# A change to a kernel

A Trainium2 kernel in Tile. Each change is traced through the code before it is run; then its result is given, and at the end why.

## The inputs

From the reference program:

~~~python
D_MODEL = 1024
BATCH = 1
SEQ = 512
DEPTH = 2
N_MIXERS = 2
N_A_LAYERS = (DEPTH + 1) // 2
N_B_LAYERS = DEPTH // 2
HG_EXPAND = 128
HG_HEADS = D_MODEL // HG_EXPAND
HG_KDIM = HG_EXPAND
HG_VDIM = D_MODEL // HG_HEADS
HG_CHUNK = 32
ATT_HEAD_DIM = 128
ATT_HEADS = D_MODEL // ATT_HEAD_DIM
DILATED_GROUPS = ((128, 1), (512, 4), (2048, 16))
N_GROUPS = len(DILATED_GROUPS)
ATT_QKV_COLS = N_GROUPS * 3 * ATT_HEADS * ATT_HEAD_DIM
ROPE_THETA = 500000.0
ROPE_DIM = ATT_HEAD_DIM // 4
D_FF = -(-(8 * D_MODEL) // (3 * 256)) * 256
NORM_EPS = 1e-6
kernel_name = 'hybrid_hgrn2_dilated_attn_block'
_drawn_inputs = setup_inputs
def setup_inputs(seed: int = 0) -> dict:
    key = jax.random.key(seed)
    ks = jax.random.split(key, 16)
    D = D_MODEL
    nrm = jax.random.normal
    x = nrm(ks[0], (BATCH, SEQ, D), jnp.float32)
    c = nrm(ks[1], (BATCH, D), jnp.float32)
    offset = jax.random.randint(ks[2], (BATCH, 1), 0, 1024, dtype=jnp.int32)
    positions = offset + jnp.arange(SEQ, dtype=jnp.int32)[None, :]
    ada_w = nrm(ks[3], (DEPTH, D, 6 * D), jnp.float32) * (0.5 * D ** -0.5)
    ada_b = nrm(ks[4], (DEPTH, 6 * D), jnp.float32) * 0.02
    norm_g = 1.0 + 0.05 * nrm(ks[5], (DEPTH, 4, D), jnp.float32)
    hgrn_w_in = nrm(ks[6], (N_A_LAYERS, D, 4 * D), jnp.float32) * D ** -0.5
    hgrn_lower_bounds = 1.0 + 0.5 * nrm(ks[7], (N_A_LAYERS, D), jnp.float32)
    hgrn_norm_g = 1.0 + 0.05 * nrm(ks[8], (N_A_LAYERS, D), jnp.float32)
    hgrn_w_out = nrm(ks[9], (N_A_LAYERS, D, D), jnp.float32) * D ** -0.5
    attn_w_in = nrm(ks[10], (N_B_LAYERS, D, ATT_QKV_COLS), jnp.float32) * D ** -0.5
    attn_w_out = nrm(ks[11], (N_B_LAYERS, D, D), jnp.float32) * D ** -0.5
    ffn_w_in = nrm(ks[12], (DEPTH, D, 2 * D_FF), jnp.float32) * D ** -0.5
    ffn_w_out = nrm(ks[13], (DEPTH, D_FF, D), jnp.float32) * D_FF ** -0.5
    return {'x': x, 'c': c, 'positions': positions, 'ada_w': ada_w, 'ada_b': ada_b,
            'norm_g': norm_g, 'hgrn_w_in': hgrn_w_in, 'hgrn_lower_bounds': hgrn_lower_bounds,
            'hgrn_norm_g': hgrn_norm_g, 'hgrn_w_out': hgrn_w_out, 'attn_w_in': attn_w_in,
            'attn_w_out': attn_w_out, 'ffn_w_in': ffn_w_in, 'ffn_w_out': ffn_w_out}
def setup_inputs(seed=0):
    import zlib
    import numpy as np
    out = dict(_drawn_inputs(seed))
    spreads = {}
    factors = {}
    for name, (base, spread) in spreads.items():
        noise = np.random.default_rng([zlib.crc32(name.encode()), seed]).standard_normal(out[name].shape)
        drawn = base * np.exp(spread * noise) if base else spread * noise
        out[name] = jnp.asarray(drawn.astype(out[name].dtype))
    for name, factor in factors.items():
        out[name] = (out[name] * factor).astype(out[name].dtype)
    return out
~~~

## The kernel

This version passes the check below. Parts that the changes do not touch are left out, as marked.

~~~python
from contextlib import ExitStack
import heapq
import numpy as np
import concourse.bass as bass
import concourse.tile as tile
from concourse import mybir
from concourse.masks import make_identity
F32 = mybir.dt.float32
F32R = mybir.dt.float32r
I32 = mybir.dt.int32
AF = mybir.ActivationFunctionType
OP = mybir.AluOpType
P = 128
S = 512
D = 1024
KT = D // P
NT = S // P
DFF = 2816
NF = DFF // P
# ... lines 20 to 22 left out
ORDERED = {mybir.EngineType.PE, mybir.EngineType.Activation, mybir.EngineType.DVE, mybir.EngineType.Pool}
# ... lines 24 to 31 left out
class Stream:
    def __init__(self, nc, pool, items, raws, parts):
        self.nc, self.pool, self.items, self.raws, self.parts = nc, pool, items, raws, parts
        self.loaded = 0
        self.done = 0
        self.raw = {}
        self.ready = []
        self.wpos = [i for i, it in enumerate(items) if it[0] == "w"]
        self.taken = 0
# ... lines 41 to 45 left out
        t = self.pool.tile([P, 2048], F32, name=f"raw{i}", tag="raw", bufs=self.raws)
# ... lines 47 to 59 left out
        self.raw[i] = t
    def fill(self, most=99):
        real = lambda i: self.items[i][1] is not None
        while self.loaded < len(self.items) and sum(map(real, range(self.done, self.loaded))) + real(self.loaded) <= self.raws:
            if most == 0:
                return
            most -= 1
            self._load(self.loaded)
            self.loaded += 1
# ... lines 69 to 83 left out
    def pieces(self, n, flat=False):
        i = self.done
        t = self.raw.pop(i)
        hi, lo = self.places(i)
        self.ready.append((hi, lo))
        self.done += 1
        rows = 1 if flat else KT
        size = 2048 // rows // n
        cut = lambda a, k: a.rearrange("p (k c) -> p k c", k=rows)[:, :, k * size:(k + 1) * size]
        def pair(k):
            return (lambda: self.nc.scalar.copy(cut(hi, k), cut(t, k)),
                    lambda: self.nc.vector.tensor_sub(cut(lo, k), cut(t, k), cut(hi, k).bitcast(F32)))
        return [pair(k) for k in range(n)]
# ... lines 97 to 101 left out
    def places(self, i, first=0):
# ... lines 103 to 107 left out
    def take(self, ahead=None):
        ahead = self.parts - 1 if ahead is None else ahead
        k = min(self.taken + ahead, len(self.wpos) - 1)
        stop = next((i for i in range(self.done, len(self.items)) if self.items[i][0] in WHOLE), len(self.items))
        self.process_to(min(self.wpos[k] + 1, stop))
        if k == len(self.wpos) - 1:
            self.process_to(stop)
        self.taken += 1
        return self.ready.pop(0)
class Plan:
    LATE = {"PE": 0.55, "DMA": 0.3}
    def __init__(self):
        self.tasks, self.names, self.seq = [], {}, {}
    def add(self, eng, cost, fn=None, r=(), w=(), goal=None, late=None, urgent=False, other=None):
        t = dict(id=len(self.tasks), eng=eng, cost=cost, fn=fn, goal=goal, urgent=urgent, other=other,
                 late=self.LATE.get(eng, 0.08) if late is None else late, deps=set(), outs=[])
        for keys, writes in ((r, False), (w, True)):
            for key in keys:
                base, sub = key[:2], key[2:]
                n = self.names.setdefault(base, {"made": None, "subs": {}})
                if n["made"] is not None:
                    t["deps"].add(n["made"])
                s = n["subs"].setdefault(sub, [None, []])
                if s[0] is not None:
                    t["deps"].add(s[0])
                if writes:
                    t["deps"].update(s[1])
                    n["subs"][sub] = [t["id"], []]
                else:
                    s[1].append(t["id"])
        t["deps"].discard(t["id"])
        self.tasks.append(t)
        return t["id"]
    def place(self, tag, bufs, make):
        k = self.seq[tag] = self.seq.get(tag, -1) + 1
        base = (tag, k % bufs)
        n = self.names.setdefault(base, {"made": None, "subs": {}})
        t = self.add(None, 0.0, None, w=[("order", tag)])
        deps = self.tasks[t]["deps"]
        for last, readers in n["subs"].values():
            deps.update(readers + ([] if last is None else [last]))
        if n["made"] is not None:
            deps.add(n["made"])
        self.names[base] = {"made": t, "subs": {}}
        box = []
        self.tasks[t]["fn"] = lambda e: box.append(make())
        return Place(base, box)
    def run(self):
# ... lines 156 to 164 left out
        left = {t["id"]: len(t["deps"]) for t in ts}
        ready, free, wait, done, now = {}, {}, {}, [], 0.0
        events = []
        def finish(t, at):
            for o in t["outs"]:
                u = ts[o]
                late = 0.0 if u["eng"] == t["eng"] else t["late"]
# ... lines 172 to 176 left out
        def enter(t):
            wait.setdefault(t["eng"], []).append(t["id"])
            if t["other"]:
                wait.setdefault(t["other"][0], []).append(t["id"])
# ... lines 181 to 185 left out
        while events:
            now = heapq.heappop(events)
            moved = True
            while moved:
                moved = False
                for eng in list(wait):
                    able = [i for i in wait[eng] if ready[i] <= now + 1e-9]
# ... lines 193 to 195 left out
                    for i in able:
                        soon = [u for u in wait[eng] if now + 1e-9 < ready[u] < now + ts[i]["cost"] - 0.15 and ts[u]["urgent"]
# ... lines 198 to 203 left out
                    wait[t["eng"]].remove(i)
# ... lines 205 to 228 left out
class Fillers:
    def __init__(self):
        self.at = {}
        self.n = 0
    def add(self, when, fn):
        self.at.setdefault(max(when, self.n), []).append(fn)
    def tick(self):
        for fn in self.at.pop(self.n, []):
            fn()
        self.n += 1
# ... lines 239 to 241 left out
def block_kernel(tc, x, c, positions, ada_w, ada_b, norm_g, hgrn_w_in, lower, hgrn_norm_g, hgrn_w_out,
# ... lines 243 to 249 left out
    with ExitStack() as ctx:
        ctx.enter_context(tc.tile_pool(name="shift", bufs=1, side="right")).tile([P, 16], F32, name="shift_r")
# ... lines 252 to 255 left out
        uid = [0]
        def bank(tag):
            uid[0] += 1
            return psum.tile([P, 512], F32, name=f"ps_{tag}{uid[0]}", tag=tag, bufs={"mm": 4, "a": 2, "b": 2}[tag])
        def fresh(p, shape, tag, bufs=1, dt=F32):
            uid[0] += 1
            return p.tile(shape, dt, name=f"{tag}{uid[0]}", tag=tag, bufs=bufs)
# ... lines 263 to 291 left out
        gates = {}
# ... lines 293 to 353 left out
        def row_fin(l, v, hf):
            def run(raw):
# ... lines 356 to 359 left out
                if by_pe(l, v):
                    b = bank("b")
# ... lines 362 to 373 left out
        def ada_seq(*vecs):
            res, last = [], None
            for l, v in vecs:
                for hf in range(2):
                    res.append([ada_item(l, v, hf, 0)])
                    res.append(([fin_item(*last)] if last else []) + [ada_item(l, v, hf, 1)])
                    last = (l, v, hf)
            return res + [[], [fin_item(*last)]]
# ... lines 382 to 389 left out
        def weave(ws, others, first, every=1):
            res, o, n = [], list(others), 0
            for i, w in enumerate(ws):
                res.append(w)
                while i >= first + n * every and o:
                    res += o.pop(0)
                    n += 1
            return res + [i for g in o for i in g]
        items = []
        W = hgrn_w_in[0]
        hg = []
        for p in range(4):
            hg += [win(W, D + p * 256), win(W, p * 256)]
            if p:
                hg.append(win(W, 3 * D + (p - 1) * 256))
        hg.append(win(W, 3 * D + 3 * 256))
        hg_o = [wtok(hgrn_w_out[0], kq, hf * 512) for hf in range(2) for kq in range(2)]
        PLAIN = (3, 2)
        def ffn_ws(l):
            a, w = [], ffn_w_in[l]
            for j in range(PLAIN[l]):
                a += [win(w, j * 256), win(w, DFF + j * 256)]
            for f in range(2 * PLAIN[l], NF):
# ... lines 413 to 423 stand in the diff
        AW = attn_w_in[0]
        def av(g, hf):
            return [wtok(AW, kq, (g * 3 + 2) * D + hf * 512) for kq in range(2)]
        by_seven = lambda g: g > 0
        def aqk(g, hd):
            w = [AW[:, (g * 3 + k) * D + hd * P:(g * 3 + k) * D + (hd + 1) * P].rearrange("(k p) n -> p k n", p=P) for k in range(2)]
            return ("quarters", (w[1], w[0])) if by_seven(g) else ("w", tuple(w))
        order, at = [], []
        def values(hf, gs):
            for g in gs:
                order.append(("v", g, hf))
                at.extend([("half", w[1]) for w in av(g, hf)])
        def pairs(hd, gs=range(3)):
            for g in gs:
                order.append(("qk", g, hd))
                at.append(aqk(g, hd))
        def woven(others, every):
            items.extend(weave(at, others, 0, every))
            at.clear()
        for hf in range(2):
            at += av(0, hf)
        pairs(0, (0, 1))
        values(0, (1, 2))
        woven([], 1)
        late = ada_seq((1, 2), (1, 3))
# ... lines 449 to 451 left out
        woven(late[:6], 2)
        values(1, (1, 2))
# ... lines 454 to 456 left out
        woven(late[6:], 2)
        items += [wtok(attn_w_out[0], kq, hf * 512) for hf in range(2) for kq in range(2)]
        f1a, f1b = ffn_ws(1)
        items += f1a + weave(f1b[:9], ada_seq((1, 5)), 0) + f1b[9:]
        st = Stream(nc, wp, items, 2, 3)
        fl = Fillers()
        uh = base.tile([P, KT, S], F32R, name="uh")
        ul = base.tile([P, KT, S], F32R, name="ul")
        def split(hi, lo, src):
            act.copy(hi, src)
            dve.tensor_sub(lo, src, hi.bitcast(F32))
        def three(ps, ah, al, bh, bl, start, stop, part=False):
            pe.matmul(ps, ah, bh, start=start, stop=False, skip_group_check=part)
            pe.matmul(ps, ah, bl, start=False, stop=False, skip_group_check=part)
            pe.matmul(ps, al, bh, start=False, stop=stop, skip_group_check=part)
        def block(whi, wlo, c0, width, ps=None, tok=slice(0, S), kts=range(KT), u=(uh, ul)):
            ps = bank("mm") if ps is None else ps
            for kt in kts:
                a = kt * width + c0
                three(ps[:, tok], whi[:, a:a + P], wlo[:, a:a + P], u[0][:, kt, tok], u[1][:, kt, tok], kt == 0, kt == KT - 1)
# ... lines 477 to 483 left out
        class Turn:
# ... lines 485 to 499 left out
            def gated(self, t, k):
                self.yg[t, k] = fresh(self.pl, [P, 512], "yg", 6)
                dve.tensor_mul(self.yg[t, k], self.y[k][t], self.gate[:, k * 512:(k + 1) * 512])
# ... lines 503 to 525 left out
            def flip(self, t, banks):
                self.b[t] = banks
                for kt in range(KT):
# ... lines 529 to 538 left out
                        act.activation(u[:, k], src, AF.Identity, bias=B, scale=A)
                    else:
                        dve.tensor_scalar(u[:, k], src, A, B, op0=OP.mult, op1=OP.add)
            def hi_of(self, t, q):
                act.copy(uh[:, q * 4:q * 4 + 4, t * P:(t + 1) * P], self.u[t, q])
            def lo_of(self, t, q, sub):
                q4, tok = slice(q * 4, q * 4 + 4), slice(t * P, (t + 1) * P)
                sub.tensor_sub(ul[:, q4, tok], self.u[t, q], uh[:, q4, tok].bitcast(F32))
            def parts_of(self, t, q, sub=pool):
                self.hi_of(t, q)
# ... lines 549 to 571 stand in the diff
                three(y, oh[kt][:, tok], ol[kt][:, tok], w[0][:, c], w[1][:, c], kt == 0, kt == KT - 1)
            def mm(t, kts):
                if t not in y1:
# ... lines 575 to 622 stand in the diff
            n.sq_y(1, 0)
            n.gated(1, 0)
            n.sq_y(2, 0)
            n.upds(0)
            n.sq_y(3, 0)
            n.gated(2, 0)
            n.r_h(0)
            hi_a()
            n.xn(0)
            mm(1, range(8))
# ... lines 633 to 639 left out
            mm(2, range(4))
            n.flip(0, [bank("b"), bank("b")])
# ... lines 642 to 648 left out
            st.fill()
            mm(3, range(4))
            (hi_a, lo_a), (hi_b, lo_b) = st.pieces(2)
            mm(2, range(4, 6))
            n.flip(1, [bank("b"), bank("b")])
# ... lines 654 to 656 left out
            mm(2, range(6, 8))
# ... lines 658 to 666 left out
            mm(3, range(4, 8))
# ... lines 668 to 703 left out
            tok = slice(256, S)
# ... lines 705 to 742 left out
        def token_sums(th, tl, room, uh=uh, ul=ul):
# ... lines 744 to 751 left out
            def cut():
                for k in (3, 0, 2, 1):
                    act.copy(th[:, k], t[k])
                    dve.tensor_sub(tl[:, k], t[k], th[:, k].bitcast(F32))
            return cut
        def seven_products(fs, mid, seeded, spare, th, tl):
# ... lines 758 to 763 left out
            def shift():
# ... lines 765 to 872 left out
        def ffn(l, first, close, nxt, side):
            turns.close()
            close()
            with ExitStack() as fx:
# ... lines 877 to 880 left out
                with ExitStack() as qx:
# ... lines 882 to 887 left out
                    for j in range(PLAIN[l]):
# ... lines 889 to 898 left out
                        if j == 0:
                            cut = token_sums(th, tl, midt[:, NF - 8:])
# ... lines 901 to 907 left out
                roll = fx.enter_context(tc.tile_pool(name=f"roll{l}", bufs=1, side=bass.opposite_side(side)))
                y0 = [bank("mm") for _ in range(NT)]
                y1 = [bank("a"), bank("b"), bank("a"), bank("b")]
                parts = {}
                def part(f):
                    oh, ol = fresh(roll, [P, S], "oh", 5, F32R), fresh(roll, [P, S], "ol", 5, F32R)
# ... lines 914 to 918 left out
                def prods(t, f, w, k, halves=(0, 1)):
                    oh, ol = parts[f]
                    tok = slice(t * P, (t + 1) * P)
                    for n in halves:
                        a = slice(k * D + n * 512, k * D + (n + 1) * 512)
                        three((y0, y1)[n][t], oh[:, tok], ol[:, tok], w[0][:, a], w[1][:, a], f == 0, f == NF - 1)
                for j in range(NJ - 2):
                    if j == 2 and l == 0:
                        with tc.tile_pool(name="angles", bufs=1, side=bass.opposite_side(side)) as rp:
# ... lines 928 to 934 left out
                ws = [st.take(), st.take(1)]
# ... lines 936 to 939 left out
                def mm(t, ks=range(4)):
                    for k in ks:
                        prods(t, NF - 4 + k, ws[k // 2], k % 2)
# ... lines 943 to 1032 left out
        vp = hx.enter_context(tc.tile_pool(name="h_v", bufs=1))
        v_tok = vp.tile([P, NT, D], F32, name="v_tok")
        first, vraw, vhi, vlo = {}, {}, {}, {}
# ... lines 1036 to 1112 left out
        def u_hi(e, tok=slice(0, S)):
            act.activation(uh[:, e, tok], xnT[:, e, tok], AF.Identity, bias=cols[:, 0, e:e + 1], scale=cols[:, 1, e:e + 1])
        def u_lo(e, sub, tok=slice(0, S)):
# ... lines 1116 to 1129 left out
        def v_pass(e, which, hf, t):
            tok = slice(t * P, (t + 1) * P)
# ... lines 1132 to 1144 left out
        early, late = slice(0, 256), slice(256, S)
# ... lines 1146 to 1149 left out
        with tc.manual_schedule(engines=ORDERED):
# ... lines 1151 to 1274 left out
        otp = hx.enter_context(tc.tile_pool(name="h_ot", bufs=1))
        oT = heads_of(otp)
        cx = hx.enter_context(ExitStack())
# ... lines 1278 to 1285 left out
        def tok_proj(done):
            ws = [st.take(), st.take(1)]
            for t in range(NT):
                ps = bank("mm")
                tok = slice(t * P, (t + 1) * P)
# ... lines 1291 to 1388 left out
        def core_d(g):
            hd = g["hd"]
            tb = bank("a")
            for b in range(NT):
                pe.transpose(tb[:, b * P:(b + 1) * P], g["on"][:, b * P:(b + 1) * P], ident)
            act.activation(oT[hd], tb, AF.Copy, scale=hng[:, hd:hd + 1])
        def gate_pair(p):
            whi, wlo = st.take()
            for k in range(2):
                ps = block(whi, wlo, k * P, 256)
                sg = fresh(qp, [P, S], "Q", 2)
                act.activation(sg, ps, AF.Sigmoid)
                dve.tensor_mul(sg, sg, ps)
                fl.add(fl.n + (2 if p < 3 else 4),
                       lambda hd=2 * p + k, sg=sg: dve.tensor_mul(oT[hd], oT[hd], sg))
                fl.tick()
# ... lines 1405 to 1408 left out
        for p in range(4):
            tiles = []
            whi, wlo = st.take()
            for k in range(2):
                ps = block(whi, wlo, k * P, 256)
                T = fresh(sb, [P, S], "T", 3)
                K = fresh(sc, [P, S], "K", 2)
                act.activation(T, ps, AF.Sigmoid)
                act.activation(K, ps, AF.Sigmoid, scale=-1.0)
                tiles.append([T, K])
                fl.tick()
            whi, wlo = st.take()
            for k in range(2):
                ps = block(whi, wlo, k * P, 256)
                Q = fresh(qp, [P, S], "Q", 2)
                act.activation(Q, ps, AF.Sigmoid)
                dve.tensor_mul(Q, Q, ps)
                tiles[k].append(Q)
                if k == 1:
                    for i in range(2):
                        n = fl.n + i
                        g = {}
                        fl.add(n, lambda g=g, a=(2 * p + i, *tiles[i]): g.update(head_prep(*a)))
                        fl.add(n + LAG, lambda g=g: core_a(g))
                        fl.add(n + LAG + 1, lambda g=g: core_b(g))
                        fl.add(n + LAG + 2, lambda g=g: core_c(g))
                        fl.add(n + LAG + 3, lambda g=g: core_d(g))
                fl.tick()
            if p:
                gate_pair(p - 1)
# ... lines 1439 to 1445 stand in the diff
        scr = dpool.tile([NH, 2, S, 2], F32, name="scr")
        h_away = dpool.tile([NT, P, D], F32, name="h_away")
        back = lambda t: lambda: act.dma_start(h[:, t], h_away[t])
        heads = {}
        def open_attention():
            ctx.enter_context(hx)
            otp = hx.enter_context(tc.tile_pool(name="a_ot", bufs=1))
            oT.extend(heads_of(otp))
            store.append(otp)
            hx.enter_context(cx)
            vp = cx.enter_context(tc.tile_pool(name="a_v", bufs=1))
            V.extend(vp.tile([P, NT, 512], F32, name=f"V{g}") for g in range(3))
            banks = {}
            def v_prod(ws, t, kts):
                if t not in banks:
                    banks[t] = bank("mm")
                tok = slice(t * P, (t + 1) * P)
                for kt in kts:
                    w = slice((kt % 4) * 512, (kt % 4 + 1) * 512)
                    three(banks[t], uh[:, kt, tok], ul[:, kt, tok], ws[kt // 4][0][:, w], ws[kt // 4][1][:, w],
                          kt == 0, kt == KT - 1)
                if kts[-1] == KT - 1:
                    act.copy(V[0][:, t], banks[t])
            return v_prod
        ffn(0, first, h0.close, ((1, 0), open_attention), "right")
# ... lines 1471 to 1477 left out
        ap = cx.enter_context(tc.tile_pool(name="a_core", bufs=1))
        mkx = cx.enter_context(ExitStack())
        mk = mkx.enter_context(tc.tile_pool(name="a_short", bufs=1))
        maskN = mk.tile([P, 256], F32, name="maskN")
        maskR = mk.tile([P, 256], F32, name="maskR")
        upx = cx.enter_context(ExitStack())
        up = upx.enter_context(tc.tile_pool(name="a_u", bufs=1))
        up.tile([P, 96], F32, name="pad")
        apart = [up.tile([P, KT, S], F32R, name=f"apart{k}") for k in range(2)]
        for kt in range(KT):
# ... lines 1488 to 1495 left out
        for m in (maskN, maskR):
            sl = slice(P, 256) if m is maskN else slice(0, P)
# ... lines 1498 to 1530 left out
        def scores(hd, g):
# ... lines 1532 to 1542 left out
            if g == 0:
                PN, sN, nN = st_["PN"], st_["sN"], st_["nN"]
# ... lines 1545 to 1562 left out
            else:
                PR, mR = st_["PR"], st_["mR"]
# ... lines 1565 to 1597 left out
        def merge_r(hd):
            st_ = heads[hd]
            wR = weights_of(st_["sR"], st_["oR"])
            for r in range(NT):
                dve.tensor_scalar(st_["PR"][:, r], st_["PR"][:, r], wR[:, r:r + 1], None, op0=OP.mult)
        def merge_n(hd):
            st_ = heads[hd]
            wN = weights_of(st_["sN"], st_["oN"])
            for t in range(NT):
                lo = 0 if t else P
                dve.tensor_scalar(st_["PN"][:, t, lo:256], st_["PN"][:, t, lo:256], wN[:, t:t + 1], None, op0=OP.mult)
        def flip(src, ts, half):
# ... lines 1610 to 1613 left out
            pt = h[:, 3, flip_no[0] % 2 * 512:flip_no[0] % 2 * 512 + 512]
# ... lines 1615 to 1620 left out
        def flips_r(hd):
            st_ = heads[hd]
            st_["p1"] = flip(st_["PR"], range(4), 0)
            st_["p2"] = flip(st_["PR"], range(4), 1)
        def flips_n(hd):
            st_ = heads[hd]
            st_["p0"] = flip(st_["PN"], range(1, 4), 0)
            st_["pn"] = flip(st_["PN"], range(4), 1)
        def pv_r(hd):
            st_ = heads[hd]
            hs = slice((hd % 4) * P, (hd % 4 + 1) * P)
            b = bank("b")
            for r in range(NT):
                sl = slice(r * P, (r + 1) * P)
                pe.matmul(b[:, sl], V[1][:, r, hs], st_["p1"][:, sl], start=True, stop=False)
                pe.matmul(b[:, sl], V[2][:, r, hs], st_["p2"][:, sl], start=False, stop=True)
            act.copy(L4(oT[hd]), V4(b))
        def pv_n(hd):
            st_ = heads.pop(hd)
            hs = slice((hd % 4) * P, (hd % 4 + 1) * P)
            b = bank("b")
            for t in range(NT):
                sl = slice(t * P, (t + 1) * P)
                pe.matmul(b[:, sl], V[0][:, t, hs], st_["pn"][:, sl], start=True, stop=t == 0)
                if t:
                    pe.matmul(b[:, sl], V[0][:, t - 1, hs], st_["p0"][:, sl], start=False, stop=True)
            dve.tensor_add(oT[hd], oT[hd], b)
        plan = Plan()
        ticks, clock = Fillers(), [0.0]
        at_item, places_of = [st.done], {}
        ready_first = list(range(len(st.ready)))
# ... lines 1652 to 1656 left out
        mm_of = lambda tag="mm": plan.place(tag, 4 if tag == "mm" else 2, lambda: bank(tag))
        slot = lambda tag, bufs, shape, pl: plan.place(tag, bufs, lambda: fresh(pl, shape, tag, bufs))
        def PE(cost, fn, r=(), w=()):
            plan.add("PE", cost, lambda e: fn(), r, w, goal=clock[0])
            clock[0] += cost
        def ACT(cost, fn, r=(), w=(), **k):
            plan.add("ACT", cost, lambda e: fn(), r, w, **k)
        def DVE(cost, fn, r=(), w=(), **k):
            plan.add("DVE", cost, lambda e: fn(), r, w, **k)
        def POOL(cost, fn, r=(), w=(), **k):
            plan.add("POOL", cost, lambda e: fn(), r, w, **k)
        def COPY(fn, r=(), w=()):
            plan.add("SP", 0.1, lambda e: fn(), r, w, late=2.4)
        def load_next():
            def make():
                while st.items[st.loaded][1] is None:
                    st.raw[st.loaded] = None
                    st.loaded += 1
                st._load(st.loaded)
                st.loaded += 1
                return st.raw[st.loaded - 1]
            p = plan.place("raw", 2, make)
            plan.add("DMA", 3.4, None, w=[p()], late=2.2)
            queue.append(p)
        queue = []
        for i in range(st.done, st.loaded):
            if st.items[i][1] is not None:
# ... lines 1684 to 1690 stand in the diff
                raw = queue.pop(0)
                if kq[0] == 0:
                    acc_of[l, v, hf] = plan.place("acc", 2, acc_place)
                a = acc_of[l, v, hf]
                for k in range(4):
                    def chunk(k=k):
                        r, sc = V4(raw.t)[:, k], cond[:, kq[0] * 4 + k:kq[0] * 4 + k + 1]
                        if kq[0] * 4 + k == 0:
                            dve.tensor_scalar(a.t, r, sc, None, op0=OP.mult)
                        else:
                            dve.scalar_tensor_tensor(a.t, r, sc, a.t, op0=OP.mult, op1=OP.add)
                    DVE(0.68, chunk, [raw()], [a()])
                if kq[0] == 1:
                    POOL(3.3, lambda: pool.partition_all_reduce(a.t, a.t, P, bass.bass_isa.ReduceOp.add), w=[a()])
                done_with_raw()
                return
            a = acc_of.pop((l, v, hf))
            if kind == "do":
                col = ("col", (l, v, hf))
                for k in range(4):
                    c = l * 4 + v - (1 if v > 2 else 0)
                    DVE(0.36, lambda k=k: to_col(cols[:, c, hf * 4 + k:hf * 4 + k + 1], a.t, k), [a()], [col + (k,)])
                DVE(0.3, lambda: col_done(l, v, slice(hf * 4, hf * 4 + 4)), [col + (k,) for k in range(4)])
                return
            raw = queue.pop(0)
            if hf == 0:
                gates[l, v] = plan.place("gate", 1, lambda: fresh(base, [P, D], "gate", 1))
            place = gates[l, v]
            half_of = lambda: place.t[:, hf * 512:(hf + 1) * 512]
            DVE(0.65, lambda: dve.tensor_add(half_of(), a.t, raw.t[:, 0:512]), [a(), raw()], [place(hf)])
            DVE(0.7, lambda: dve.scalar_tensor_tensor(half_of(), half_of(), 1.0, raw.t[:, 512:D], op0=OP.add, op1=OP.mult),
                [raw()], [place(hf)])
            done_with_raw()
        def next_weights():
            while True:
                item = st.items[at_item[0]]
                at_item[0] += 1
                if item[0] in ("w", "quarters", "half"):
                    return queue.pop(0)
                condition(item)
        def split_place(first):
            return plan.place("hl", 3, lambda: st.part_tiles(first))
        def products(cost, dst, key, terms, begin, reads):
            def go():
# ... lines 1735 to 1740 stand in the diff
        t_of = lambda i: [[a[:, i, k] for a in (th, tl)] for k in range(4)]
        t1, T3, T4, t2 = (t_of(i) for i in range(4))
        def turned(g, rows, q, k, last=False):
            rot = slot("rot", 1, [P, 256], mk)
            DVE(0.37, lambda: dve.stream_shuffle(rot.t, rows.t, [(i + 16) % 32 for i in range(32)]), [rows(i) for i in range(4)], [rot()])
            DVE(0.36, lambda: dve.tensor_mul(rot.t, rot.t, cs[:, 1]), w=[rot()])
            DVE(0.36, lambda: dve.tensor_mul(rows.t, rows.t, cs[:, 0]), w=[rows(i) for i in range(4)])
            DVE(0.36, lambda: dve.tensor_add(rows.t, rows.t, rot.t), [rot()], [rows(i) for i in range(4)])
            if g and not last:
# ... lines 1750 to 1764 left out
        def new_rows():
# ... lines 1766 to 1769 left out
            return plan.place("rows", 2, make)
        def sevens(g, hd):
            s_ = {}
            def cut(part, k):
                raw, p = s_["raw"], s_["p1"]
                ACT(0.58, lambda: act.copy(Q(p.t[0], part), Q(raw.t, k)), [raw(k)], [p("h", part)])
                DVE(0.62, lambda: dve.tensor_sub(Q(p.t[1], part), Q(raw.t, k), Q(p.t[0], part).bitcast(F32)), [raw(k), p("h", part)], [p("l", part)])
            def add(to, k):
                raw = s_["raw"]
                DVE(0.62, lambda: dve.tensor_add(Q(raw.t, to), Q(raw.t, to), Q(raw.t, k)), [raw(k)], [raw(to)])
            def prepare_1():
                s_["raw"] = r = next_weights()
                plan.add(None, 0.0, None, [r()], [r(k) for k in range(4)])
                s_["p1"] = split_place(R0)
                cut(0, 1)
                add(1, 0)
                cut(1, 1)
                add(0, 2)
                add(1, 2)
                cut(2, 1)
                add(1, 3)
            def prepare_2():
                raw = s_["raw"]
                s_["p2"] = p = split_place(R0)
                for n in (1, 0):
                    two = slice(n * 1024, n * 1024 + 1024)
                    keys = [2 * n, 2 * n + 1]
# ... lines 1797 to 1816 left out
            def products_2():
                first, both, u2, u4 = s_["b"]
# ... lines 1819 to 1826 left out
                def keys(n, src, b):
# ... lines 1828 to 1841 left out
        def plain(g, hd):
            s_ = {}
            def prepare():
# ... lines 1845 to 1850 left out
                for n in range(2):
                    two = slice(n * 1024, n * 1024 + 1024)
# ... lines 1853 to 1882 left out
        def value_unit(i, hf):
# ... lines 1884 to 1889 left out
            def cut(tile, o, k, c):
                p, raw = ps[tile], raws[k]
                ACT(1.0, lambda: act.copy(G(p.t[0], o), C(raw.t, c)), [raw(c)], [p("h", o)])
                DVE(1.15, lambda: dve.tensor_sub(G(p.t[1], o), C(raw.t, c), G(p.t[0], o).bitcast(F32)), [raw(c), p("h", o)], [p("l", o)])
            def add(to, one, two):
                (a, ca), (b, cb), (d, cd) = to, one, two
                DVE(1.15, lambda: dve.tensor_add(C(raws[a].t, ca), C(raws[b].t, cb), C(raws[d].t, cd)),
                       [raws[b](cb), raws[d](cd)], [raws[a](ca)])
# ... lines 1898 to 1954 left out
        def scores_of(hd, g):
            st_ = heads[hd]
            q, k = st_.pop(("q", g)), st_.pop(("k", g))
            qk = [q(0), q(1), k(0), k(1)]
            if g == 0:
                PN, pn = PNs[hd % 2], ("PN", hd % 2)
                st_["PN"] = PN
                sN, nN = st_["sN"], st_["nN"] = slot("sN", 2, [P, NT, 2], ap), slot("nN", 2, [P, NT], ap)
                for t2 in range(2):
                    b = mm_of("a")
                    def go(t2=t2, b=b):
                        for t in (2 * t2, 2 * t2 + 1):
                            o, f = (t % 2) * 256, 0 if t else P
                            pe.matmul(b.t[:, o + f:o + 256], q.t[:, t * P:(t + 1) * P], k.t[:, (t - 1) * P + f:(t + 1) * P],
                                      start=True, stop=True)
# ... lines 1970 to 1986 left out
            PR, mR, sR, nR = st_["PR"], st_["mR"], st_["sR"], st_["nR"]
            b = mm_of("a")
            def go():
                for r in range(NT):
                    sl = slice(r * P, (r + 1) * P)
                    pe.matmul(b.t[:, sl], q.t[:, sl], k.t[:, sl], start=True, stop=True)
# ... lines 1993 to 2023 left out
        def merged(hd):
# ... lines 2025 to 2031 left out
            for t in range(NT):
                o = 0 if t else P
                ACT(0.42, lambda t=t, o=o: act.activation(st_["PN"][:, t, o:256], st_["PN"][:, t, o:256], AF.Copy, scale=f.t[:, 0, t:t + 1]),
                    [f(0)], [("PN", hd % 2, t)])
        def flipped(hd, name, which, ts, hf):
            st_ = heads[hd]
            src = st_[which]
            b = mm_of("a")
            reads = [("PR", 0, hf + 1, t) for t in ts] if which == "PR" else [("PN", hd % 2, t) for t in ts]
            def go():
                for t in ts:
                    pe.transpose(b.t[:, t * P:(t + 1) * P], src[:, t, hf * P:(hf + 1) * P], ident)
            PE(0.114 * len(ts), go, reads, [b()])
# ... lines 2045 to 2047 left out
            pt = plan.place("pt", 2, make)
            o = ts[0] * P
            ACT(0.6, lambda: act.copy(pt.t[:, o:], b.t[:, o:]), [b()], [pt()])
            st_[name] = pt
        whole_v = lambda g: [("V", g, n) for n in "XYZU"]
        def sums_r(hd):
            st_ = heads[hd]
            hs = slice((hd % 4) * P, (hd % 4 + 1) * P)
            b, p1, p2 = mm_of("b"), st_["p1"], st_["p2"]
            def go():
                for r in range(NT):
                    sl = slice(r * P, (r + 1) * P)
                    pe.matmul(b.t[:, sl], V[1][:, r, hs], p1.t[:, sl], start=True, stop=False)
                    pe.matmul(b.t[:, sl], V[2][:, r, hs], p2.t[:, sl], start=False, stop=True)
            PE(1.8, go, [p1(), p2()] + whole_v(1) + whole_v(2), [b()])
            ACT(1.05, lambda: act.copy(L4(oT[hd]), V4(b.t)), [b()], [("oT", hd)])
        def sums_n(hd):
            st_ = heads[hd]
            hs = slice((hd % 4) * P, (hd % 4 + 1) * P)
            b, p0, pn = mm_of("b"), st_["p0"], st_["pn"]
            def go():
                for t in range(NT):
                    sl = slice(t * P, (t + 1) * P)
                    pe.matmul(b.t[:, sl], V[0][:, t, hs], pn.t[:, sl], start=True, stop=t == 0)
                    if t:
                        pe.matmul(b.t[:, sl], V[0][:, t - 1, hs], p0.t[:, sl], start=False, stop=True)
            PE(1.6, go, [p0(), pn(), ("V", 0)], [b()])
            DVE(0.63, lambda: dve.tensor_add(oT[hd], oT[hd], b.t), [b()], [("oT", hd)])
            if hd == 3:
                plan.add("SP", 0.1, lambda e: act.dma_start(V[0], v_away), [], [("V", 0)], late=6.0)
        def begin_head(i):
            heads[i] = {}
            n = ticks.n
            ticks.add(n + 3, lambda: scores_of(i, 0))
            ticks.add(n + 5, lambda: scores_of(i, 1))
            ticks.add(n + 7, lambda: scores_of(i, 2))
            ticks.add(n + 9, lambda: merged(i))
            ticks.add(n + 10, lambda: [flipped(i, f"p{k + 1}", "PR", range(4), k) for k in range(2)])
# ... lines 2086 to 2092 stand in the diff
            else:
                two = sevens(g, i) if by_seven(g) else plain(g, i)
                steps += [("qk", g, i, k, *p) for k, p in enumerate(two)]
        ahead = 0
        for n, (kind, g, hd, k, prepare, go) in enumerate(steps):
            while ahead < min(len(steps), n + 3):
                steps[ahead][4]()
                ahead += 1
            if kind == "qk" and g == 0:
                begin_head(hd)
            if kind == "v" and (n == 0 or steps[n - 1][0] != "v"):
                for fn in ticks.at.pop(ticks.n, []):
                    fn()
# ... lines 2106 to 2136 stand in the diff
TC_ARGS = dict(schedule_with_timeline_sim=True)
_OUTS = [((1, S, D), 'float32')]
def _inv_freq():
    f = (500000.0 ** (-np.arange(0, 32, 2, dtype=np.float64) / 32)).astype(np.float32)
    return np.tile(f, 8).reshape(P, 1)
def kernel(**inputs):
    import concourse.bacc as bacc
    from concourse.bass_utils import run_bass_kernel_spmd
    nc = bacc.Bacc("TRN2", target_bir_lowering=False, num_devices=1, dynamic_dma_scratch_size=2048)
# ... lines 2146 to 2150 left out
    for name, a in arrays.items():
        args.append(nc.dram_tensor(name, a.shape, mybir.dt.from_np(a.dtype), kind="ExternalInput").ap())
    for i, (shape, dtype) in enumerate(_OUTS):
        args.append(nc.dram_tensor(f"out_{i}_dram", shape, mybir.dt.from_np(np.dtype(dtype)), kind="ExternalOutput").ap())
# ... lines 2155 to 2158 left out
~~~

## The check

Each version is built for the chip and then run in the instruction-level simulator with its race detector on. The run must end, and the outputs must be finite and agree with the reference within bounds. A version can fail by a data race, a semaphore race, a deadlock, NaN or inf, wrong values, a read of memory that it has not written, or a refusal by the build. The simulator fills memory that was never written with NaN and refuses most reads of bytes that still belong to an earlier tile. Tile gives a tile its slot at its first write; tiles of one tag take their slots in the order in which the code first writes them, while other ready work may be reordered; a deadlock over slots is found when the kernel is built.

## Change 1, to the kernel above

~~~diff
--- before.py
+++ after.py
@@ -413,11 +413,12 @@
                 a.append(("quarters", tuple(w[:, c:c + P].rearrange("(k p) n -> p k n", p=P) for c in (DFF + f * P, f * P))))
             return a, [wrow(ffn_w_out[l], j) for j in range(NF // 2)]
         gate_loads, gate_fins = ada_halves(0, 5)
-        items += weave(hg, ada_seq((0, 2), (0, 4), (0, 3)), 1)
-        items += weave(hg_o, [g for g in ada_seq((1, 4)) if g], 0, 0.5)
+        shift = ada_seq((1, 4))
+        items += weave(hg, ada_seq((0, 2), (0, 4), (0, 3)), 1) + shift[0]
+        items += weave(hg_o, shift[1:4], 0)
         f0a, f0b = ffn_ws(0)
         n0 = 2 * PLAIN[0]
-        items += weave(f0a[:n0], gate_loads[:2] + [gate_fins[:1]], 2) + f0a[n0:]
+        items += weave(f0a[:n0], shift[5:] + gate_loads[:2] + [gate_fins[:1]], 2) + f0a[n0:]
         gate = gate_loads[2:]
         rest = ada_seq((1, 1), (1, 0))
         items += weave(f0b, gate + [gate_fins[1:] + rest[0]] + rest[1:], 0, 0.8)
@@ -549,23 +550,21 @@
                 self.lo_of(t, q, sub)
         def heads_of(otp):
             return [fresh(otp, [P, S], *(("oT", 7) if hd < 6 else ("oT_late", 2))) for hd in range(NH)]
-        def mixer_out(oT, otp, groups, gate, l, side, close, tail=None):
-            aux = ExitStack()
-            oh, ol = [], []
-            def parts(n):
-                uid[0] += 1
-                pp = aux.enter_context(tc.tile_pool(name=f"parts{uid[0]}", bufs=1, side=bass.opposite_side(side)))
-                place = not oh
-                for _ in range(n):
-                    oh.append(fresh(pp, [P, S], f"oh{len(oh)}", 1, F32R))
-                if place:
-                    pp.tile([P, 72], F32, name=f"pad{uid[0]}")
-            def cut(kt):
-                ol.append(fresh(otp, [P, S], *(("oT", 7) if kt < 7 else ("oT_late", 2)), F32R))
-                split(oh[kt], ol[kt], oT[kt])
-            parts(groups[0])
-            y0 = [bank("mm") for _ in range(NT)]
-            y1 = {}
+        def out_parts(aux, oh, n, side):
+            uid[0] += 1
+            pp = aux.enter_context(tc.tile_pool(name=f"parts{uid[0]}", bufs=1, side=bass.opposite_side(side)))
+            place = not oh
+            for _ in range(n):
+                oh.append(fresh(pp, [P, S], f"oh{len(oh)}", 1, F32R))
+            if place:
+                pp.tile([P, 72], F32, name=f"pad{uid[0]}")
+        low_place = lambda otp, kt: fresh(otp, [P, S], *(("oT", 7) if kt < 7 else ("oT_late", 2)), F32R)
+        def mixer_out(oT, otp, gate, l, side, close, made=None):
+            if made is None:
+                aux, oh, ol, y0, y1 = ExitStack(), [], [], [bank("mm") for _ in range(NT)], {}
+                out_parts(aux, oh, KT, side)
+            else:
+                aux, oh, ol, y0, y1, ws = made
             def prods(y, t, kt, w):
                 tok = slice(t * P, (t + 1) * P)
                 c = slice((kt % 4) * 512, (kt % 4 + 1) * 512)
@@ -575,48 +574,22 @@
                     y1[t] = bank("a")
                 for kt in kts:
                     prods(y1[t], t, kt, ws[kt // 4])
-            if tail is None:
+            if made is None:
                 for kt in range(KT):
                     if kt % 4 == 0:
                         w = st.take()
-                    cut(kt)
+                    ol.append(low_place(otp, kt))
+                    split(oh[kt], ol[kt], oT[kt])
                     for t in range(NT):
                         prods(y0[t], t, kt, w)
                 ws = [st.take(1), st.take(0)]
-            else:
-                with tc.manual_schedule(engines=ORDERED):
-                    for kt in range(3):
-                        cut(kt)
-                    for kt in range(KT):
-                        if kt % 4 == 0:
-                            w = st.take(0)
-                        if kt == KT - 1:
-                            ws = [st.take(0), st.take(0)]
-                            mm(0, range(7))
-                        for t in range(NT):
-                            prods(y0[t], t, kt, w)
-                        if kt == 0:
-                            for fn in tail[-1]:
-                                fn()
-                            parts(groups[1])
-                        if kt < 4:
-                            cut(kt + 3)
-                        for fn in tail.get(kt, ()):
-                            fn()
-                        if kt == 6:
-                            cut(7)
-                        if kt in (4, 5):
-                            for hi_f, lo_f in st.pieces(2, True):
-                                hi_f()
-                                lo_f()
-                            st.fill()
             close()
             n = Turn(side, y0, y1, gate, (l, 1))
             fixed.enter_context(tc.manual_schedule(engines=ORDERED))
             (hi_a, lo_a), (hi_b, lo_b) = st.pieces(2)
             n.sq_y(0, 0)
             n.gated(0, 0)
-            mm(0, range(8) if tail is None else (7,))
+            mm(0, range(8) if made is None else (7,))
             n.sq_y(0, 1)
             n.gated(0, 1)
             n.r_y(0)
@@ -1439,7 +1412,7 @@
         gate_pair(3)
         cx.close()
         tcx.close()
-        first = mixer_out(oT, otp, (8,), gates.pop((0, 2)), 0, "left", lambda: None)
+        first = mixer_out(oT, otp, gates.pop((0, 2)), 0, "left", lambda: None)
         h0 = hx
         hx, cx = ExitStack(), ExitStack()
         oT, V, store = [], [], []
@@ -1684,7 +1657,7 @@
                 queue.append(plan.place("raw", 2, lambda i=i: st.raw[i]))
         def done_with_raw():
             load_next()
-        acc_of = {}
+        acc_of, of_units = {}, []
         def condition(item):
             kind, src, _, (l, v, hf, *kq) = item
             if kind == "ada":
@@ -1735,6 +1708,7 @@
                 todo = [p for t in terms() for p in t]
                 for i, (x, y) in enumerate(todo):
                     pe.matmul(dst(), x, y, start=begin and i == 0, stop=i == len(todo) - 1, skip_group_check=True)
+            of_units.append(len(plan.tasks))
             PE(cost, go, reads, [key])
         triple = lambda xh, xl, yh, yl: ((xh, yh), (xh, yl), (xl, yh))
         a_of = lambda r, c: [[a[:, r * 4 + k, c * 256:c * 256 + 256] for a in apart] for k in range(4)]
@@ -2086,7 +2060,7 @@
             ticks.add(n + 11, lambda: sums_r(i))
             ticks.add(n + 11, lambda: [flipped(i, "p0", "PN", range(1, 4), 0), flipped(i, "pn", "PN", range(4), 1)])
             ticks.add(n + 12, lambda: sums_n(i))
-        steps, after = [], []
+        steps = []
         for kind, g, i in order:
             if kind == "v":
                 steps += [("v", None, None, k, *p) for k, p in enumerate(value_unit(g - 1, i))]
@@ -2106,31 +2080,70 @@
             go()
             if kind == "qk" and by_seven(g):
                 ticks.tick()
-        for _ in range(2):
+        aux, oh, ol, y1 = ExitStack(), [], [], {}
+        rows_of, ws, opened = [], [], ("opened", 0)
+        def out_weights():
             raw, p = next_weights(), plan.place("hl", 3, lambda: st.part_tiles(0))
             for n in range(2):
                 two = slice(n * 1024, n * 1024 + 1024)
-                ACT(1.0, lambda raw=raw, p=p, two=two: act.copy(p.t[0][:, two], raw.t[:, two]), [raw()], [p("h", n)], goal=clock[0])
-                DVE(1.15, lambda raw=raw, p=p, two=two: dve.tensor_sub(p.t[1][:, two], raw.t[:, two], p.t[0][:, two].bitcast(F32)),
-                    [raw(), p("h", n)], [p("l", n)], goal=clock[0])
+                ACT(1.0, lambda two=two: act.copy(p.t[0][:, two], raw.t[:, two]), [raw()], [p("h", n)])
+                DVE(1.15, lambda two=two: dve.tensor_sub(p.t[1][:, two], raw.t[:, two], p.t[0][:, two].bitcast(F32)), [raw(), p("h", n)], [p("l", n)])
             done_with_raw()
-            after.append(p)
+            ws.append(p)
+        def open_parts(n, after, close):
+            t = plan.add(None, 0.0, lambda e: (close(), out_parts(aux, oh, n, "left")), [], [opened + (len(rows_of),)])
+            plan.tasks[t]["deps"].update(after)
+            rows_of.extend([opened + (len(rows_of),)] * n)
+        def out_cut(kt):
+            ACT(0.58, lambda: act.copy(oh[kt], oT[kt]), [("oT", kt), rows_of[kt]], [("oh", kt)])
+            def low():
+                ol.append(low_place(store[0], kt))
+                dve.tensor_sub(ol[kt], oT[kt], oh[kt].bitcast(F32))
+            ours.add(len(plan.tasks))
+            DVE(0.62, low, [("oT", kt), ("oh", kt)], [("ol", kt), ("lows", 0)])
+        def out_prods(b, t, kt, w):
+            tok, c = slice(t * P, (t + 1) * P), slice((kt % 4) * 512, (kt % 4 + 1) * 512)
+            def go():
+                three(b.t, oh[kt][:, tok], ol[kt][:, tok], w.t[0][:, c], w.t[1][:, c], kt == 0, kt == KT - 1)
+            PE(0.68, go, [("oh", kt), ("ol", kt)] + [w(a, kt % 4 // 2) for a in "hl"], [b()])
+        def come_back(t, keys):
+            plan.add("ACT", 0.1, lambda e: back(t)(), [], keys, late=6.0)
+        ours = set()
+        out_weights()
+        out_weights()
+        open_parts(3, of_units, upx.close)
+        for kt in range(3):
+            out_cut(kt)
+        y0 = [mm_of() for _ in range(NT)]
+        last = ticks.n
+        for kt in range(KT):
+            if kt == 7:
+                y1[0] = mm_of("a")
+                for k in range(7):
+                    out_prods(y1[0], 0, k, ws[2 + k // 4])
+            for t in range(NT):
+                out_prods(y0[t], t, kt, ws[kt // 4])
+            for _ in range({0: 3, 2: 1, 4: 1, 5: 1, 6: 1}.get(kt, 0)):
+                ticks.tick()
+            if kt == 0:
+                open_parts(5, [t["id"] for t in plan.tasks if t["eng"] == "PE" or t["eng"] == "DVE" and t["id"] not in ours], mkx.close)
+                come_back(0, [("PN", 0, t) for t in range(NT)])
+            if kt < 4:
+                out_cut(kt + 3)
+            if kt == 5:
+                come_back(2, [("PR", 0, g, r) for g in (1, 2) for r in range(NT)])
+                come_back(1, [("PN", 1, t) for t in range(NT)])
+            if kt == 6:
+                assert not ticks.at
+                come_back(3, [plan.place("pt", 2, lambda: None)() for _ in range(2)])
+                out_cut(7)
+            if kt in (4, 5):
+                out_weights()
         with tc.manual_schedule(engines=ORDERED | {mybir.EngineType.SP}):
             planned = plan.run()
-        st.ready += [tuple(p.t) for p in after]
-        st.done, st.taken = at_item[0], st.taken + sum(k == "qk" and not by_seven(g) for k, g, _ in order)
-        for st_ in heads.values():
-            for name, p in st_.items():
-                if isinstance(p, Place):
-                    st_[name] = p.t
-        for name, p in gates.items():
-            if isinstance(p, Place):
-                gates[name] = p.t
-        upx.close()
-        tail = {-1: [lambda: pv_n(6), lambda: scores(7, 2), mkx.close], 2: [lambda: merge_r(7), back(0)], 3: [lambda: merge_n(7)],
-                4: [lambda: flips_r(7)], 5: [lambda: pv_r(7), lambda: flips_n(7), back(2)], 6: [lambda: pv_n(7), back(1)],
-                7: [back(3)]}
-        first = mixer_out(oT, store[0], (3, 5), gates.pop((1, 2)), 1, "left", cx.close, tail)
+        st.done, st.taken = at_item[0], st.taken + 4 + sum(k == "qk" and not by_seven(g) for k, g, _ in order)
+        made = aux, oh, ol, [b.t for b in y0], {0: y1[0].t}, [p.t for p in ws[2:]]
+        first = mixer_out(oT, store[0], gates.pop((1, 2)).t, 1, "left", cx.close, made)
         ffn(1, first, hx.close, None, "right")
 _INS = ['x', 'c', 'positions', 'ada_w', 'ada_b', 'norm_g', 'hgrn_w_in', 'hgrn_lower_bounds', 'hgrn_norm_g',
         'hgrn_w_out', 'attn_w_in', 'attn_w_out', 'ffn_w_in', 'ffn_w_out']
~~~

### Trace

1. Hunks in order.
 - Items: `ada_seq((1, 4))` is split into `shift[0]` after `hg`, `shift[1:4]` among `hg_o`, and `shift[5:]` in `f0a[:6]`.
 - `mixer_out`: `parts` becomes `out_parts` and `low_place`; `tail` and `groups` give way to `made` (tags `oh*`, `oT`, `oT_late`).
 - The call for layer 0 loses `(8,)`.
 - `of_units` collects the ids of `products` tasks.
 - `after` goes.
 - The end of attention, formerly run by hand in `tail`, becomes plan tasks: four weights (`raw` 2, `hl` 3), pool closings, cuts, y0 (`mm` 4), y1[0] (`a`), reloads of `h`.

2. Is a conditioning item lost? `ada_seq((1,4))` gives [ada 0,0], [ada 0,1], [ada 1,0], [fin 0, ada 1,1], [], [fin 1]. Index 4 is the empty list, so nothing is lost. `weave(hg_o, shift[1:4], 0)` inserts after hg_o[0], [1], [2], so hg_o[3] is last and f0a[0] follows it. The final `st.take(0)` stops at that weight, so `pieces(2)` meets f0a[0], as it must. In `weave(f0a[:n0], ..., 2)` four groups go in after positions 2, 3, 4, 5, with fin 1 before the gate loads. f0a[1] and f0a[2] still follow f0a[0] directly, so the second `pieces` finds a weight. The `shift` defined inside `seven_products` is a local of that function.

3. Layer 0 in `mixer_out`: `out_parts(aux, oh, KT, side)` makes oh0..oh7 and the 72-column pad, as `(8,)` did. `low_place` is appended before `split` writes it. `ws` is bound in both branches before `mm` uses it. Hidden lines 633 to 703 might name `tail`; nothing printed does.

4. Do seven ticks exhaust `ticks`, or does `assert not ticks.at` fire? In the printed loop ticks come once per seven step, and the number of parts returned by `sevens` is hidden. If it were two and nothing else ticked, the loop would end at n7+4, and seven ticks would reach only n7+10, leaving n7+11 and n7+12. The removed tail fixes the count instead: after the loop it ran `pv_n(6)` and `scores(7, 2)`, with `pv_r(6)` and `scores(7, 1)` already done. So the end lies above n6+11 and at most n6+12, and above n7+5 and at most n7+7. Six ticks per head fit: the end is n7+6 = n6+12. That satisfies both.

5. From n7+6, kt=0 gives three ticks: `sums_n(6)`, `scores_of(7,2)`, an empty one. kt=2 gives n7+9 `merged(7)`, kt=4 gives n7+10 the PR flips, kt=5 gives n7+11 `sums_r(7)` and the PN flips, kt=6 gives n7+12 `sums_n(7)`. Seven ticks end exactly; the assert at kt=6 stands after the tick and holds. `out_cut(7)` is recorded after `sums_n(7)` and reads `("oT", 7)`.

6. Weights. Four `hl` places over three slots: ws0 s, ws1 s+1, ws2 s+2, ws3 s. ws3 is recorded at the end of kt=5; ws0 is last read by `ws[kt // 4]` at kt=3, so all its readers are in the dependency list. ws1 is read until kt=7 in its own slot. The y1 products read `ws[2 + k // 4]`. Their keys `w(a, kt % 4 // 2)` match `p("h", n)`, `p("l", n)`: kt%4=3 reads columns 1536..2047, in n=1.

7. Raw tiles. Each `out_weights` pops one raw, records its readers, then calls `load_next`, which takes that same slot of two. After four, the queue holds f1a[0] and f1a[1], and `st.raw` has both. `st.done = at_item[0]` is f1a[0], where `pieces(2)` starts. `taken + 4` replaces four takes. All four weights leave through the plan, so `st.ready` needs no addition.

8. Are pools closed too early? `open_parts(3, of_units, upx.close)` depends on every `products` task; `of_units.append(len(plan.tasks))` is the id that the following `PE` receives. All units have been recorded by then. `apart` appears in `a_of`, fed to products. Whether some other task reads a tile of `a_u` is not printed.

9. `mkx.close` depends on all PE tasks and all DVE tasks outside `ours`, gathered after the three ticks, so `scores_of(7,2)` with its mask is included. `rot` is used by DVE alone. ACT writers of q or k rows precede the DVE and PE users. `merged(7)` comes later; if its hidden slot `f` were in `mk` it would fail, but the printed score statistics use `ap`. The dependencies on kt=0 products go back to `low(0)`, which needs only the first opening, so there is no cycle. Stack order is a_short, then a_u: a_u closes first, and the second `open_parts` is recorded after the kt=0 products that need the first. The sizes, 3 then 5, equal the removed `(3, 5)`.

10. Keys of the openings: the first writes `("opened",0,0)` and extends rows 0..2 with it; the second writes `("opened",0,3)` for rows 3..7. `out_cut(3)` is recorded after the second opening. `oh[kt]` is indexed only when the task runs, after its opening.

11. Low parts. Tag `oT` has seven slots: heads 0..5 and one free. ol0 takes the free one, and ol1 takes that of oT[0], whose last readers are the oh0 copy and `low(0)`. `("lows", 0)` orders all lows, so `ol.append` and the first writes go 0 to 7. ol6 follows oT[5]; ol7 is `oT_late`, where oT[6] and oT[7] sit, and oT[6] is free after `low(6)`. `low(6)` needs `sums_n(6)`, recorded at kt=0. No write waits for something behind itself.

12. Reloads of `h`. `come_back(0)` writes `("PN",0,t)`, after the flips of head 6 at n6+11. `come_back(2)` comes after the PR flips of kt=4, with keys `("PR",0,g,r)` matching `hf + 1`. `come_back(1)` is recorded after the tick in which `flipped(7, ...)` reads PN 1. `come_back(3)` takes two fresh `pt` places, which depend on all readers of the previous ones, p0 and pn in `sums_n(7)` included. One question is whether `lambda: None` leaves a broken place; only its key is used.

13. PSUM. y0 takes the four `mm` banks; the later ticks ask for `a` and `b`. Each y0 bank carries one group, kt=0 start to kt=7 stop. y1[0] starts at k=0, seven products in the plan, then `mm(0, (7,))` adds the last with stop; `t not in y1` is false, so no new bank. The PSUM page of the Trainium skill says that the first matmul of a group clears the bits of its whole bank on the quadrants it writes; no other group shares these banks while they are open. Each operand is SBUF float32r on PE; the new ACT and DVE operations read and write SBUF.

14. Objects handed on: `b.t`, `y1[0].t`, `p.t` (a pair used as w[0], w[1]), and `gates.pop((1, 2)).t`. The gate is made by `condition` in the plan, as the (1, 2) items lie after the first half of the values of groups 1 and 2. The heads are all finished, so dropping their conversion loses nothing.

15. Weighing. No printed line fails. The riskiest new access is the ACT copy into oh[3..7], whose pool opens after `a_short` is closed; the dependency list given to `open_parts(5, ...)` closes it for the visible users. The remaining risk lies in hidden users of `mk` or `up` and in leftover names. The forecast is a pass.

Verdict before the run: it passes the check (chance of passing: 80 in 100).

### Result

The version passed the check.

## Why change 1 passed

A near version read memory that it had not written, or went out of bounds:

~~~text
RuntimeError: Attempt to read data for sbuf tensor hiq59_10845 (id: 1008) accessed memory that's potentially conflicting with
  - hiq44_9585 (line 103, 
~~~

From that version to this one:

~~~diff
--- before.py
+++ after.py
@@ -2087,6 +2087,6 @@
             for n in range(2):
                 two = slice(n * 1024, n * 1024 + 1024)
-                ACT(1.0, lambda: act.copy(p.t[0][:, two], raw.t[:, two]), [raw()], [p("h", n)])
-                DVE(1.15, lambda: dve.tensor_sub(p.t[1][:, two], raw.t[:, two], p.t[0][:, two].bitcast(F32)), [raw(), p("h", n)], [p("l", n)])
+                ACT(1.0, lambda two=two: act.copy(p.t[0][:, two], raw.t[:, two]), [raw()], [p("h", n)])
+                DVE(1.15, lambda two=two: dve.tensor_sub(p.t[1][:, two], raw.t[:, two], p.t[0][:, two].bitcast(F32)), [raw(), p("h", n)], [p("l", n)])
             done_with_raw()
             ws.append(p)
~~~

The place that could most easily have broken is `out_weights`. Its lambdas are stored by `plan.add` and called only in `plan.run()`, after the `for n in range(2)` loop has ended. In Python a free name in a lambda is looked up at the call.

In the near version, therefore, both copies and both subtractions used the last `two`, `slice(1024, 2048)`. Columns 0 to 1023 of the high and low tiles were never written. The keys `p("h", n)` and `p("l", n)` still told the plan that both halves were done. `out_prods` reads the first half for `kt % 4` of 0 and 1, so it met bytes left by an earlier holder of the slot. The message fits: a read of `hiq59_10845` conflicts with `hiq44_9585`. It is likely the high part of an output weight and an earlier tile in its slot; the consuming instruction is not named.

The passing version writes `lambda two=two:`, which fixes each half when the lambda is made. `raw` and `p` need no such binding here, because each call of `out_weights` has its own. The old loop over `range(2)` stood directly in the kernel's body, in no helper of its own, and bound all three: `raw=raw, p=p, two=two`. The rule comes from the code and Python; the message reports a read of bytes that still belong to an earlier tile, which an unwritten half gives, but it does not name the half. `kt`, `t` and `b` in the other new closures are function parameters.

On a chip. No chip run of this version is shown, and a pass in the simulator leaves that open.

The trace in hindsight. The forecast was right. 

Steps 4 to 7 carried most of the weight, and their numbers recount: seven ticks (3+1+1+1+1) end at `n7+12`, four weights pass over three `hl` slots, and column 1536 lies in half 1.

Step 6 checked the keys `p("h", n)` but never whether each delayed lambda writes the half its key claims. Step 10 looked at late evaluation for `oh[kt]` only. The near version's fault was thus untested by the trace.

Steps 4, 8 and 9 leaned on left-out lines: the number of parts of `sevens`, and the users of `a_u` and `mk`. The pass settles those doubts for the simulator only.

To carry over. When directly issued code becomes lambdas stored in a plan and run later, check each loop variable in them: it must be bound as a default or be a parameter of the enclosing call, because the dependency keys are computed at once and will not show the slip.
